# A change to a kernel

A Trainium2 kernel in raw Bass. Each change is traced through the code before it is run; then its result is given, and at the end why.

## The inputs

From the reference program:

~~~python
D_MODEL = 1024
BATCH = 1
SEQ = 256
DEPTH = 2
CTX_LEN = 256
GRID_W = 64
MLA_HEADS = 4
QK_NOPE = 64
QK_ROPE = 32
V_DIM = 64
Q_LORA = 256
KV_LORA = 128
ATTN_W = MLA_HEADS * V_DIM
Q_BLOCK = 128
ROPE_BASE = 10000.0
AXIS_DIM = QK_ROPE // 2
AXIS_FREQS = AXIS_DIM // 2
CONV_W = 256
CONV_K = 31
FOURIER_W = 256
FOURIER_GROUPS = 4
FOURIER_GDIM = FOURIER_W // FOURIER_GROUPS
SGU_W = 256
SGU_GROUPS = 4
SGU_GDIM = SGU_W // SGU_GROUPS
CHUNK = 128
MIX_W = ATTN_W + CONV_W + FOURIER_W + SGU_W
Q_OFF = 0
KV_OFF = Q_OFF + Q_LORA
ROPE_OFF = KV_OFF + KV_LORA
CONV_OFF = ROPE_OFF + QK_ROPE
FOUR_OFF = CONV_OFF + 2 * CONV_W
SGU_OFF = FOUR_OFF + FOURIER_W
GATE_OFF = SGU_OFF + 2 * SGU_W
IN_DIM = GATE_OFF + MIX_W
RMS_EPS = 1e-6
LN_EPS = 1e-5
N_MIX_HEADS = 16
HEAD_DIM = D_MODEL // N_MIX_HEADS
N_HEADS_DIL = 6
DILATED_PAIRS = ((128, 1), (512, 4), (2048, 16))
N_HEADS_DIFF = 4
DIFF_QK_DIM = HEAD_DIM // 2
N_HEADS_SB = 6
D_IN = sum(IN_SIZES)
D_FF = 2816
NORM_EPS = 1e-6
def setup_inputs(seed=0):
    out = dict(first_inputs(seed))
    for name, value in second_inputs(seed + 1).items():
        if name != "x":
            out[name + "_2"] = value
    return out
def setup_inputs(seed=0):
    import zlib
    import numpy as np
    out = dict(_drawn_inputs(seed))
    spreads = {}
    factors = {'ctx': 4.5,
     'b_ada': 3.865,
     'norm_g': 5.325,
     'q_norm_g': 8.0,
     'kv_norm_g': 8.0,
     'conv_b': 8.0,
     'conv_ln_g': 8.0,
     'conv_ln_b': 35.131,
     'b_pw': 25.939,
     'b_fourier': 23.341,
     'sgu_ln_g': 8.0,
     'sgu_ln_b': 8.0,
     'diff_subln_gain_2': 14.577}
    for name, (base, spread) in spreads.items():
        noise = np.random.default_rng([zlib.crc32(name.encode()), seed]).standard_normal(out[name].shape)
        drawn = base * np.exp(spread * noise) if base else spread * noise
        out[name] = __import__('jax').numpy.asarray(drawn.astype(out[name].dtype))
    for name, factor in factors.items():
        out[name] = (out[name] * factor).astype(out[name].dtype)
    return out
~~~

## The kernel

This version passes the check below. Parts that the changes do not touch are left out, as marked.

~~~python
from contextlib import ExitStack
import numpy as np
import concourse.bass as bass
from concourse import mybir
F32 = mybir.dt.float32
F32R = mybir.dt.float32r
ACT = mybir.ActivationFunctionType
ALU = mybir.AluOpType
AXX = mybir.AxisListType.X
P = 128
D = 1024
KD = D // P
T = 256
TT = 512
# ... lines 15 to 20 left out
CONV_K = 31
PAD = CONV_K // 2
CONV_AHEAD = 22
# ... lines 24 to 37 left out
RING = 3
# ... lines 39 to 42 left out
class Marks:
# ... lines 44 to 46 left out
    def sem(self, stage):
        if stage not in self.sems:
            self.sems[stage] = self.ctx.enter_context(self.nc.semaphore(stage))
        return self.sems[stage]
    def done(self, stage, *key):
        s = self.sem(stage)
        self.counts[stage] = self.counts.get(stage, 0) + 1
        self.table[(stage,) + key] = self.counts[stage]
        return s, 1
    def at(self, stage, *key):
        return self.sem(stage), self.table.get((stage,) + key, 1)
# ... lines 58 to 108 left out
    for L in range(2):
# ... lines 110 to 114 left out
PB = projection_banks()
# ... lines 116 to 140 left out
def program(nc, I, out, table):
    ctx = ExitStack()
    with ctx:
# ... lines 144 to 146 left out
        done, at = M.done, M.at
# ... lines 148 to 151 left out
        ring, ring_low = twins("weight_ring", [P, RING, 2048], "weight_ring_low", [P, RING, 2048])
# ... lines 153 to 169 left out
        SG, SGL = twins("gated", [P, KD, TT], "gated_low", [P, KD, TT], first)
        xn_blocks = SG[:, :, :].rearrange("p a b -> p (a b)").rearrange("p (t d) -> p t d", t=4)
        gate_row, hH = twins("gate_rows", [P, 2, 1024], "hT_high", [P, KD, TT], first)
        hT, hL = twins("hT", [P, KD, TT], "hT_low", [P, KD, TT], first)
        FH = sb("first_high", [P, 2, 1024], first, F32R)
        q_tile, QH = twins("query", [P, 4, 512], "first_high_2", [P, 2, 1024], first)
        SGH = hL
# ... lines 177 to 243 left out
        B = [ctx.enter_context(nc.psum_tensor(f"bank{i}", [P, 512], F32)) for i in range(8)]
# ... lines 245 to 257 left out
        base = {}
# ... lines 259 to 270 left out
        WIN = {}
        for L in range(2):
# ... lines 273 to 315 left out
        for L in range(2):
# ... lines 317 to 323 left out
        def slot(n):
            return ring[:, n % RING, :]
        def filled(n):
            return slot_loaded[n % RING], 16 * (n // RING + 1 + sum(m <= n and m % RING == n % RING for m in two_part))
        def cols(n, w=256):
            return slot(n)[:, 0:8 * w].rearrange("p (k n) -> p k n", k=8)
        def rows(n):
            return slot(n).rearrange("p (r n) -> p r n", r=2)
        def step(v, j, per):
            return v if j is None else j * per + v
        def y_out(i, t, hf):
            return (s_used, unit_base[i + 1]) if (t, hf) == (1, 1) else at("y_ready", "site", i, t, hf)
        def unit_source(U):
            n, half, kind = UNITS2[U]
            return cols(n)[:, :, half * P:(half + 1) * P] if kind == "c" else rows(n)[:, half, :]
        def unit_in(W, U):
            w = W[:, U % SPLIT, :]
            return w.rearrange("p (k n) -> p k n", k=8) if UNITS2[U][2] == "c" else w
# ... lines 342 to 366 stand in the diff
            def fill(n, src, w):
                if n - RING in last_unit:
                    sp.wait_ge(s_low, last_unit[n - RING] + 1)
                elif n >= RING:
                    sp.wait_ge(*at(*LAST[n - RING]))
                if n in two_part:
                    for q in range(2):
                        sp.dma_start(cols(n)[:, :, q * P:(q + 1) * P], src[q]).then_inc(slot_loaded[n % RING], 16)
                    return
                dst = cols(n, w) if w else rows(n)
                sp.dma_start(dst, src).then_inc(slot_loaded[n % RING], 16)
# ... lines 378 to 382 left out
            n_first = base[("ffn", 0)]
# ... lines 384 to 387 left out
            def ffn(idx, last_down):
# ... lines 389 to 396 left out
                with sp.Fori(0, FFN_PAIRS - 2) as j:
                    for q, src in enumerate((g, u, d)):
                        n = b0 + 3 + q
                        sp.wait_ge(s_low, j * 6 + (last_unit[n - RING] + 1))
                        s = src[bass.ds(j + 1, 1)]
                        dst = cols(n) if q < 2 else rows(n)
                        sp.dma_start(dst, s.rearrange("i p a n -> p (i a) n")).then_inc(slot_loaded[n % RING], 16)
# ... lines 404 to 425 left out
        def _(pool):
# ... lines 427 to 447 left out
            def layer(L):
# ... lines 449 to 475 left out
                for t in range(nq // P):
                    for n in range(2):
                        if (t, n) in ADDED[L]:
                            continue
                        pool.wait_ge(*at("out_scaled", "b1", L, t, n))
                        x = xt(t)[:, n * 512:(n + 1) * 512]
                        pool.tensor_tensor(x, x, ytmp[:, n, :], ALU.add).then_inc(*done("x_updated", "b1", L, t, n))
# ... lines 483 to 505 left out
        def _(act):
# ... lines 507 to 515 left out
            act.wait_ge(*at("set_up"))
# ... lines 517 to 527 stand in the diff
                A(SGH[:, b, :], SG[:, b, :], ACT.Copy).then_inc(*done("first_high", "branch", b))
            def gate_copy(L, v, hf):
                act.wait_ge(*at("gate_rows", L, v, hf))
                A(GB[:, v, hf * 512:(hf + 1) * 512], B[GATE_BANK[L][v, hf]][:, :], ACT.Copy).then_inc(*done("gate_row_ready", L, v, hf))
# ... lines 532 to 546 left out
            def second_input(part, pairs):
                for q in pairs:
                    chunks, bank = XT2[part][q]
                    act.wait_ge(*at("x_T", "b1", 1, part, q))
                    act.wait_ge(*at("ada_ready", 1, 1))
                    for n, c in enumerate(chunks):
                        A(hT[:, c, part * T:(part + 1) * T], B[bank][:, n * T:(n + 1) * T], ACT.Identity, scale=adag[:, c, part:part + 1], bias=ada[:, 1, c, part:part + 1]).then_inc(*done("hT_ready_act", "b1", 1, part, c))
            def layer(L):
                nq = TT if L == 0 else T
# ... lines 556 to 558 left out
                    ada_copy(*ADA_START[1])
# ... lines 560 to 572 stand in the diff
                    A(hT[:, c, T:TT], B[XB[L][c]][:, T:TT], ACT.Identity, scale=adag[:, c, 1:2], bias=ada[:, L, c, 1:2]).then_inc(*done("hT_ready_act", "b1", L, c))
                    if L == 0:
                        act.wait_ge(*at("hT_ready_act", "b1", 0, c))
                        A(hH[:, c, :], hT[:, c, :], ACT.Copy).then_inc(*done("first_high", "input", c))
# ... lines 577 to 584 stand in the diff
                        act.wait_ge(*at("conv_tap", L - 1, j, CONV_K - 1))
                    else:
                        act.wait_ge(*at("set_up"))
# ... lines 588 to 620 stand in the diff
                A(rq[:, 1, :], B[5][:, :], ACT.Sqrt, bias=eps[:, 0:1], scale=1.0 / 128).then_inc(*done("kv_root", L))
# ... lines 622 to 663 stand in the diff
                        gate_copy(1, 0, hf)
                for h in range(HEADS):
                    act.wait_ge(*at("q_heads", L, h))
                    act.wait_ge(*at("conv_out", L, 1))
                    A(Q[0:NOPE, h, 0:nq], B[h][0:NOPE, 0:nq], ACT.Copy)
                    if L == 0:
                        A(Q[NOPE:QK, h, T:TT], B[h][NOPE:QK, T:TT], ACT.Copy)
                    A(csg[NOPE:QK, h // 2, (h % 2) * T:(h % 2 + 1) * T], B[h][NOPE:QK, 0:T], ACT.Copy).then_inc(*done("q_copied", L, h))
                if L == 0:
                    ada_copy(*ADA_LATER[0])
                for h in range(HEADS):
                    act.wait_ge(*at("k_heads", L, h))
                    act.wait_ge(*at("fourier_tok", L, 1))
                    A(K[0:NOPE, h, :], B[4 + h % 2][0:NOPE, :], ACT.Copy).then_inc(*done("k_copied", L, h))
                if L == 0:
                    ada_copy(*ADA_LATER[1])
                def weights(i):
                    seg, h, par = UNITS[i] + (i % 2,)
                    keys = TT if seg == 0 else T
# ... lines 683 to 685 left out
                def transposed(i):
                    seg, h = UNITS[i]
                    keys = TT if seg == 0 else T
                    for qt in range(2):
                        act.wait_ge(*at("p_T", L, seg, h, qt))
                        A(PT[i % 4][:, 0:keys // P, qt * P:(qt + 1) * P], B[2 + qt if L == 0 else 2][:, 0:keys].rearrange("p (k n) -> p k n", n=P), ACT.Copy).then_inc(*done("pT_ready", L, seg, h, qt))
                UNITS = [(seg, h) for seg in range(nq // T) for h in range(HEADS)]
                weights(0)
                for i in range(len(UNITS)):
                    if i + 1 < len(UNITS):
                        weights(i + 1)
# ... lines 697 to 703 stand in the diff
                        branch_high(2 + 2 * i)
                        branch_high(3 + 2 * i)
# ... lines 706 to 716 stand in the diff
                if U >= SPLIT:
                    act.wait_ge(s_used, step(U - SPLIT + 1, j, 6))
                A(unit_in(WH, U), unit_source(U), ACT.Copy).then_inc(s_high, 1)
# ... lines 720 to 738 left out
            def site_norm(i):
# ... lines 740 to 743 left out
                for c in range(KD):
# ... lines 745 to 748 left out
                    A(HH[:, c, :], B[X_BANK[c]][:, half * T:(half + 1) * T], ACT.Copy, scale=vT[:, 2, R_PRE + 8 * i + c:R_PRE + 8 * i + c + 1]).then_inc(*done("input_high", i, c))
# ... lines 750 to 903 left out
        def _(dve):
            TS, STT, TTn, CP = dve.tensor_scalar, dve.scalar_tensor_tensor, dve.tensor_tensor, dve.tensor_copy
            dve.wait_ge(*at("vec_transposed"))
            CP(vT[:, :, :], B[0][:, 0:384].rearrange("p (b n) -> p b n", b=3)).then_inc(*done("vec_T", 0))
            def scale_rows(site, tiles):
                for t in tiles:
# ... lines 910 to 912 left out
                    if site == ("b1", 1):
                        dve.wait_ge(*(at("y_ready", "b1", 0, 3, 1) if t == 3 else at("wout_used", 0, 3, 0)))
                    TS(XN(t), xt(t), stat[:, 12 + t:13 + t], None, ALU.mult).then_inc(*done("x_scaled", *site, t))
            def biased(m, b0, b1, stage):
                c = 64 * m + 2 * b0
                TTn(ada[:, m, b0:b1, :], B[7][:, c:c + 2 * (b1 - b0)].rearrange("p (b v) -> p b v", v=2), vT[:, m, b0:b1].unsqueeze(2).to_broadcast([P, b1 - b0, 2]), ALU.add).then_inc(*done(stage, m))
            def modulation(L, half):
                ab, lo = "p (a b) v -> p a b v", 4 * half
                if L == 0:
                    dve.wait_ge(*at("ada_T", *ADA_START[1 + 2 * half]))
                elif half == 0:
                    dve.wait_ge(*at("ada_T", 1, 6))
                    biased(0, 16, 24, "gates_biased")
                rows = B[7][:, 64 * L:64 * L + 32].rearrange("p (a b v) -> p a b v", a=2, v=2)[:, :, lo:lo + 4, :]
                bias = vT[:, L, 0:16].rearrange("p (a b) -> p a b", a=2)[:, :, lo:lo + 4].unsqueeze(3).to_broadcast([P, 2, 4, 2])
# ... lines 928 to 936 stand in the diff
            def out_scaled(L, t, hf):
                dve.wait_ge(*at("y_ready", "b1", L, t, hf))
# ... lines 939 to 941 left out
                elif L:
                    dve.wait_ge(*x_half(0, 3, hf))
                TTn(ytmp[:, hf, :], B[YB[L][t, hf]][:, :], GB[:, t // 2, hf * 512:(hf + 1) * 512], ALU.mult).then_inc(*done("out_scaled", "b1", L, t, hf))
                if (t, hf) in ADDED[L]:
                    x = xt(t)[:, hf * 512:(hf + 1) * 512]
                    dve.wait_ge(*at("out_scaled", "b1", L, t, hf))
                    TTn(x, x, ytmp[:, hf, :], ALU.add).then_inc(*done("x_added", L, t, hf))
            def second_input(part, pairs):
                for q in pairs:
                    chunks, bank = XT2[part][q]
                    dve.wait_ge(*at("x_T", "b1", 1, part, q))
                    dve.wait_ge(*at("ada_ready", 1, 1))
                    for n, c in enumerate(chunks):
                        TS(hT[:, c, part * T:(part + 1) * T], B[bank][:, n * T:(n + 1) * T], adag[:, c, part:part + 1], ada[:, 1, c, part:part + 1], ALU.mult, ALU.add).then_inc(*done("hT_ready_dve", "b1", 1, part, c))
            def layer(L):
                nq = TT if L == 0 else T
                nt = nq // P
                if L == 0:
                    scale_rows(("b1", 0), range(4))
# ... lines 961 to 979 stand in the diff
                            dve.wait_ge(*at("hT_ready_act" if q % 2 == 0 else "hT_ready_dve", "b1", 0, q))
                            TTn(hL[:, q, :], hT[:, q, :], hH[:, q, :].bitcast(F32), ALU.subtract).then_inc(*done("first_low", "input", q))
                conv = conv_steps(L)
                def taps(n):
                    for _ in range(n):
# ... lines 985 to 999 stand in the diff
                CP(krot[NOPE:QK, T:TT], B[6][NOPE:QK, T:TT]).then_inc(*done("key_rope", "copied", L))
                TTn(ropet[NOPE:QK, 0:T], B[7][NOPE:QK, 0:T], rsin, ALU.mult).then_inc(*done("key_rope", "sin", L))
# ... lines 1002 to 1015 stand in the diff
                    dve.wait_ge(*at("proj", L, "v", t))
                    dve.bn_stats(stat[:, 44:50], B[PB[L]["v", t]][:, 0:256]).then_inc(*done("v_bn", L, t))
                    CP(VN[:, t, :], B[PB[L]["v", t]][:, 0:256]).then_inc(*done("v_copied", L, t))
# ... lines 1019 to 1028 stand in the diff
                    STT(cacc[:, j, 0:nq], B[4][:, 0:nq], -1.0 / 256, cacc[:, j, 0:nq], ALU.mult, ALU.add).then_inc(*done("conv_centred", L, j))
                dve.wait_ge(*at("q_root", L))
                dve.reciprocal(rq[:, 0, 0:nq], rq[:, 0, 0:nq]).then_inc(*done("inverse", "q", L))
                dve.wait_ge(*at("inverse", "q", L))
# ... lines 1033 to 1040 stand in the diff
                STT(kvp, kvp, vT[:, L, R_KVN:R_KVN + 1], rq[:, 1, :], ALU.mult, ALU.mult).then_inc(*done("kv_latent", L))
                dve.wait_ge(*at("v_root", L))
                dve.reciprocal(stat[:, 40:40 + nt], stat[:, 40:40 + nt]).then_inc(*done("inverse", "v", L))
                dve.wait_ge(*at("inverse", "v", L))
# ... lines 1045 to 1052 stand in the diff
                dve.wait_ge(*at("conv_root", L))
                dve.reciprocal(rq[:, 0, 0:nq], rq[:, 0, 0:nq]).then_inc(*done("inverse", "conv", L))
                dve.wait_ge(*at("inverse", "conv", L))
                for j in range(2):
# ... lines 1057 to 1064 stand in the diff
                    STT(SG[:, 4 + m, 0:nq], B[4 + m][:, 0:nq], vT[:, L, R_BF + m:R_BF + m + 1], SG[:, 4 + m, 0:nq], ALU.add, ALU.mult).then_inc(*done("four_branch", L, m))
# ... lines 1066 to 1068 left out
                for m in range(2):
                    dve.wait_ge(*at("sgu_mixed", L, m))
                    dve.wait_ge(*at("u_gated", L, m))
                    TTn(SG[:, 6 + m, 0:nq], B[4 + m][:, 0:nq], U[:, m, 0:nq], ALU.mult).then_inc(*done("sgu_branch", L, m))
                for j in range(2):
# ... lines 1074 to 1077 left out
                    TTn(qn, qc, rcos.unsqueeze(1).to_broadcast([ROPE, 2, T]), ALU.mult).then_inc(*done("query_rope", "cos", L, j))
# ... lines 1079 to 1081 left out
                    TTn(part, B[j][NOPE:QK, :].rearrange("p (h n) -> p h n", h=2), rsin.unsqueeze(1).to_broadcast([ROPE, 2, T]), ALU.mult).then_inc(*done("query_rope", "sin", L, j))
                    dve.wait_ge(*at("query_rope", "sin", L, j))
                    dve.wait_ge(*at("query_rope", "cos", L, j))
                    TTn(qn, qn, part, ALU.add).then_inc(*done("query_rope", "ready", L, j))
# ... lines 1086 to 1089 left out
                def row_max(i):
                    seg, h, par = UNITS[i] + (i % 2,)
                    for qt in range(2):
                        dve.wait_ge(*at("scores", L, seg, h, qt))
                        dve.reduce_max(stat[:, 16 + 2 * par + qt:17 + 2 * par + qt], B[qt][:, 0:TT if seg == 0 else T], AXX, negate=True).then_inc(*done("neg_max", L, seg, h, qt))
# ... lines 1095 to 1103 left out
                def gated_heads(p):
# ... lines 1105 to 1108 left out
                    TTn(sl, src, sl, ALU.mult).then_inc(*done("attn_ready", L, seg, j))
                row_max(0)
                for i in range(len(UNITS)):
# ... lines 1112 to 1119 left out
                    if L == 0 and i == 5:
# ... lines 1121 to 1134 stand in the diff
                for t in range(nt):
                    for hf in range(2):
                        if (L, t, hf) != (0, 3, 1):
                            out_scaled(L, t, hf)
                        if L == 0 and (t, hf) in ((1, 1), (2, 0)):
                            scale_rows(("b1", 1), [hf ^ 1])
            def conv_steps(L):
                nseg = 2 if L == 0 else 1
                for k in range(CONV_K):
# ... lines 1144 to 1154 left out
            def low(U, j=None):
                dve.wait_ge(s_high, step(turn[U] + 1, j, 6))
                TTn(unit_in(WL, U), unit_source(U), unit_in(WH, U).bitcast(F32), ALU.subtract).then_inc(s_low, 1)
# ... lines 1158 to 1472 left out
        def _(pe):
# ... lines 1474 to 1509 left out
            def three(o, lhs, rhs, start, stop):
                for m, (x, y) in enumerate(((0, 0), (0, 1), (1, 0))):
                    last = mm(o, lhs(x), rhs(y), start=start and m == 0, stop=stop and m == 2, skip_group_check=True)
                return last
# ... lines 1514 to 1520 left out
            def layer(L):
# ... lines 1522 to 1533 left out
                def second_transposes(part, pairs):
                    for q in pairs:
                        chunks, bank = XT2[part][q]
                        for r in hand_over(bank, ("hT_ready_act" if q % 2 == 0 else "hT_ready_dve", "b1", 1, part, chunks[1])):
                            pe.wait_ge(*at(*r))
                    for t in range(2):
                        pe.wait_ge(*at("x_scaled", "b1", 1, 2 * part + t))
                        for q in pairs:
                            chunks, bank = XT2[part][q]
# ... lines 1543 to 1577 left out
                else:
                    for r in hand_over(0):
# ... lines 1580 to 1611 stand in the diff
                    bank = PB[L][name if j is None else key]
                    for r in hand_over(bank, reader):
                        pe.wait_ge(*at(*r))
                    b = B[bank]
                    for k in range(KD):
                        if first:
                            pe.wait_ge(*at("hT_ready_act" if k % 2 == 0 else "hT_ready_dve", "b1", 1, 0, k))
                        if name == "kv":
                            pe.wait_ge(*at("hT_ready_act" if k % 2 == 0 else "hT_ready_dve", "b1", 1, 1, k))
                        last = mm(b[out_rows, 0:ncol], lhs(k), hT[:, k, 0:ncol], start=(k == 0), stop=(k == KD - 1))
                    last.then_inc(*done("proj", L, *key))
                    return last
                def col(n, w, a, m):
                    return lambda k: cols(n, w)[:, k, a:a + m]
# ... lines 1626 to 1638 left out
                def key_rope(n):
# ... lines 1640 to 1649 left out
                    last.then_inc(*done("proj", L, "kr"))
# ... lines 1651 to 1679 left out
                for name, s, rd in (("a", 0, "a_ready"), ("g", 1, "conv_gate_ready"), ("q", 2, "q_part_ready")):
                    n = WIN[L, s]
                    pe.wait_ge(*filled(n))
# ... lines 1683 to 1692 left out
                pe.wait_ge(*filled(n))
# ... lines 1694 to 1698 left out
                for name, s, rd in (("f", 4, "f_ready"), ("u", 5, "u_ready")):
                    n = WIN[L, s]
                    pe.wait_ge(*filled(n))
# ... lines 1702 to 1710 left out
                n = WIN[L, 6]
                pe.wait_ge(*filled(n))
                for t in range(nt):
# ... lines 1714 to 1728 stand in the diff
                    for r in hand_over(6 + t % 2, ("fa_ready", L, t)):
# ... lines 1730 to 1735 left out
                for s in range(4):
                    n = WIN[L, 7 + s]
                    pe.wait_ge(*filled(n))
# ... lines 1739 to 1747 stand in the diff
                                    pe.wait_ge(*at(*r))
                                b = B[6 + m]
                                for sg in range(nq // T):
                                    g = 0
                                    for tl in range(2):
                                        pe.wait_ge(*at("fa_ready", L, 2 * sg + tl))
                                        for cs in range(2):
# ... lines 1755 to 1761 stand in the diff
                                b = B[4 + m]
                                for c in range(2):
# ... lines 1764 to 1770 stand in the diff
                    for r in hand_over(4 + m, ("sgu_branch", L, m)):
# ... lines 1772 to 1829 left out
                def transposes(i, qt):
                    seg, h = UNITS[i]
                    bank = 2 + qt if L == 0 else 2
# ... lines 1833 to 1838 left out
                def weighted(p):
                    seg, j = UNITS[2 * p][0], UNITS[2 * p][1] // 2
                    k0, nk = (0, 4) if seg == 0 else (2, 2)
                    bank, c = (4 + j, 0) if L == 0 else (3, j * T)
# ... lines 1843 to 1847 left out
                    for kt in range(nk):
                        pe.wait_ge(*at("v_heads_ready", L, (k0 + kt) // 2))
                        for q in range(2):
                            h = 2 * j + q
                            last = mm(B[bank][q * 64:(q + 1) * 64, c:c + T], V[:, k0 + kt, h * 64:(h + 1) * 64], PT[(2 * p + q) % 4][:, kt, :], start=(kt == 0), stop=(kt == nk - 1), skip_group_check=True)
                    last.then_inc(*done("attn", L, seg, j))
                def out_banks():
                    for t in range(nt):
                        for hf in range(2):
                            for r in hand_over(YB[L][t, hf], ("out_scaled", "b1", L, t, hf)):
# ... lines 1858 to 1860 left out
                def out_row(s, r):
                    n = base[("wout", L)] + s
                    if r == 0:
                        pe.wait_ge(*filled(n))
# ... lines 1865 to 1873 stand in the diff
                            start = s == 0 and r == 0
                            o, tok, half = B[YB[L][t, hf]][:, :], slice(t * P, (t + 1) * P), slice(hf * 512, (hf + 1) * 512)
                            if L == 0:
                                last = three(o, lambda x: g[x][:, k, tok], lambda y: w[y][:, half], start, final)
                            else:
                                last = mm(o, SG[:, k, tok], rows(n)[:, r, half], start=start, stop=final, skip_group_check=True)
                            if final:
                                last.then_inc(*done("y_ready", "b1", L, t, hf))
                    if not final:
                        last.then_inc(*done("wout_used", L, s, r))
# ... lines 1884 to 2206 left out
    for L in range(2):
# ... lines 2208 to 2218 left out
        I = {n: nc.dram_tensor("in_" + n, v.shape, _mybir.dt.from_np(v.dtype), kind="ExternalInput").ap() for n, v in arrays.items()}
# ... lines 2220 to 2227 left out
~~~

## The check

Each version is built for the chip and then run in the instruction-level simulator with its race detector on. The run must end, and the outputs must be finite and agree with the reference within bounds. A version can fail by a data race, a semaphore race, a deadlock, NaN or inf, wrong values, a read of memory that it has not written, or a refusal by the build. The simulator fills memory that was never written with NaN and refuses most reads of bytes that still belong to an earlier tile.

## Change 1, to the kernel above

~~~diff
--- before.py
+++ after.py
@@ -342,25 +342,25 @@
         def at_slot(m, j=None):
             sem, count = filled(m)
             return sem, step(count, j, 16)
-        FIRST_DONE = [("proj", 0) + e for e in [(n, j) for n in "agq" for j in range(2)] + [("kv",), ("kr",)] + [(n, j) for n in "fu" for j in range(2)] + [("v", 3)] * 2 + [("gate", j) for j in range(8)]]
-        FIRST_DONE += [("wout_used", 0, s, r) for s in range(4) for r in range(2)]
-        def first_slot(u):
-            return WIN[0, u // 2] if u < 22 else base[("wout", 0)] + (u - 22) // 2
-        def first_part(u, ring):
-            w = ring[:, first_slot(u) % RING, :]
+        FIRST_DONE = [[("proj", L) + e for e in [(n, j) for n in "agq" for j in range(2)] + [("kv",), ("kr",)] + [(n, j) for n in "fu" for j in range(2)] + [("v", 3 - 2 * L)] * 2 + [("gate", j) for j in range(8)]] for L in range(2)]
+        FIRST_DONE[0] += [("wout_used", 0, s, r) for s in range(4) for r in range(2)]
+        def first_slot(L, u):
+            return WIN[L, u // 2] if u < 22 else base[("wout", 0)] + (u - 22) // 2
+        def first_part(L, u, ring):
+            w = ring[:, first_slot(L, u) % RING, :]
             if u >= 22:
                 return w[:, (u % 2) * 1024:(u % 2 + 1) * 1024]
             a, m, width = (u % 2 * P, P, 160 if u // 2 == 3 else 256)
             return w[:, 0:8 * width].rearrange("p (k n) -> p k n", k=8)[:, :, a:a + m]
-        def first_raw(u):
-            return first_part(u, ring)
+        def first_raw(L, u):
+            return first_part(L, u, ring)
         def first_high(u):
             w = (FH if u % 4 < 2 else QH)[:, u % 2, :]
             if u >= 22:
                 return w
             return w.rearrange("p (k n) -> p k n", k=KD)
-        def first_low(u):
-            return first_part(u, ring_low)
+        def first_low(L, u):
+            return first_part(L, u, ring_low)
         block = ctx.enter_context(nc.Block())
         @block.sync
         def _(sp):
@@ -517,11 +517,13 @@
             def ada_copy(L, s):
                 act.wait_ge(*at("ada_rows", L, s + 1))
                 A(ada_row[:, ADA_ROW[L, s], :], B[ADA_BANK[L, s]][:, :], ACT.Copy).then_inc(*done("ada_copied", L, s))
-            def split_high(u):
-                act.wait_ge(*filled(first_slot(u)))
-                if u >= 4:
-                    act.wait_ge(*at(*FIRST_DONE[u - 4]))
-                A(first_high(u), first_raw(u), ACT.Copy).then_inc(*done("first_high", "weight", u))
+            def split_high(L, u):
+                act.wait_ge(*filled(first_slot(L, u)))
+                if L and u < 6:
+                    act.wait_ge(*at("y_ready", "b1", 0, 3, 1))
+                elif u >= 4:
+                    act.wait_ge(*at(*FIRST_DONE[L][u - 4]))
+                A(first_high(u), first_raw(L, u), ACT.Copy).then_inc(*done("first_high", "weight", L, u))
             def branch_high(b):
                 for stage in ((("attn_ready", 0, 0, b), ("attn_ready", 0, 1, b)) if b < 2 else ((("conv_branch", "four_branch", "sgu_branch")[b // 2 - 1], 0, b % 2),)):
                     act.wait_ge(*at(*stage))
@@ -560,13 +562,18 @@
                 else:
                     norm(("b1", 1), range(2))
                     second_input(0, (0, 2))
+                    split_high(1, 2)
+                    for c in range(KD):
+                        act.wait_ge(*at("hT_ready_act" if c % 2 == 0 else "hT_ready_dve", "b1", 1, 0, c))
+                        A(hH[:, c, 0:T], hT[:, c, 0:T], ACT.Copy).then_inc(*done("first_high", "second_input", c))
+                    split_high(1, 3)
                     norm(("b1", 1), range(2, 4))
                 for c in range(0, KD, 2) if L == 0 else ():
                     if c == 4:
                         ada_copy(*ADA_START[2])
                         ada_copy(*ADA_START[3])
-                        split_high(0)
-                        split_high(1)
+                        split_high(0, 0)
+                        split_high(0, 1)
                     act.wait_ge(*at("x_T", "b1", L, c))
                     act.wait_ge(*at("ada_ready", L, c // 4))
                     A(hT[:, c, 0:T], B[XB[L][c]][:, 0:T], ACT.Identity, scale=adag[:, c, 0:1], bias=ada[:, L, c, 0:1])
@@ -577,8 +584,8 @@
                         act.wait_ge(*at("hT_ready_dve", "b1", 0, c + 1))
                         A(hH[:, c + 1, :], hT[:, c + 1, :], ACT.Copy).then_inc(*done("first_high", "input", c + 1))
                 if L == 0:
-                    split_high(2)
-                    split_high(3)
+                    split_high(0, 2)
+                    split_high(0, 3)
                 for j in range(2):
                     act.wait_ge(*at("proj", L, "a", j))
                     if L:
@@ -588,33 +595,30 @@
                     src = B[PB[L]["a", j]][:, 0:nq].rearrange("p (s n) -> p s n", n=T)
                     A(CG[:, j, 0:nq // T, PAD:PAD + T], src, ACT.Copy).then_inc(*done("a_ready", L, j))
                     if L == 0:
-                        split_high(4 + j)
+                        split_high(0, 4 + j)
                 if L:
                     second_input(1, (0, 2))
                 for j in range(2):
                     act.wait_ge(*at("proj", L, "g", j))
                     A(csg[:, j, 0:nq], B[PB[L]["g", j]][:, 0:nq], ACT.Sigmoid).then_inc(*done("conv_gate_ready", L, j))
                     if L == 0 and j == 0:
-                        split_high(6)
+                        split_high(0, 6)
                 if L:
                     ada_copy(*ADA_NEXT[0])
                 for j in range(2):
                     act.wait_ge(*at("proj", L, "q", j))
                     A(qp[:, j, 0:nq], B[PB[L]["q", j]][:, 0:nq], ACT.Copy)
                     A(sq[:, j, 0:nq], B[PB[L]["q", j]][:, 0:nq], ACT.Square).then_inc(*done("q_part_ready", L, j))
-                    if L == 0:
-                        split_high(8 + j)
+                    split_high(L, 8 + j)
                 act.wait_ge(*at("proj", L, "kv"))
                 A(kvp, B[PB[L]["kv"]][:, :], ACT.Copy)
                 A(sq[:, 2, :], B[PB[L]["kv"]][:, :], ACT.Square).then_inc(*done("kv_part_ready", L))
-                if L == 0:
-                    split_high(10)
+                split_high(L, 10)
                 act.wait_ge(*at("proj", L, "kr"))
                 A(kpart, B[PB[L]["kr"]][:, :], ACT.Copy).then_inc(*done("kr_part_ready", L))
-                if L == 0:
-                    split_high(11)
-                else:
+                if L:
                     ada_copy(*ADA_NEXT[1])
+                split_high(L, 11)
                 act.wait_ge(*at("q_square_sum", L))
                 A(rq[:, 0, 0:nq], B[4][:, 0:nq], ACT.Sqrt, bias=eps[:, 2:3], scale=float(QK) / 256).then_inc(*done("q_root", L))
                 act.wait_ge(*at("kv_square_sum", L))
@@ -622,42 +626,40 @@
                 for j in range(2):
                     act.wait_ge(*at("proj", L, "f", j))
                     A(fT[:, j, 0:nq], B[PB[L]["f", j]][:, 0:nq], ACT.Copy).then_inc(*done("f_ready", L, j))
-                    if L == 0:
-                        split_high(12 + j)
+                    split_high(L, 12 + j)
                 act.wait_ge(*at("kr_summed", L))
                 for j in range(2):
                     act.wait_ge(*at("proj", L, "u", j))
                     A(U[:, j, 0:nq], B[PB[L]["u", j]][:, 0:nq], ACT.Copy).then_inc(*done("u_ready", L, j))
-                    if L == 0:
-                        split_high(14 + j)
+                    split_high(L, 14 + j)
                 for t in range(nq // P):
                     act.wait_ge(*at("fourier_feat", L, t))
                     A(FA[:, t, :, :], B[6 + t % 2][:, :].rearrange("p (j n) -> p j n", j=2), ACT.Copy).then_inc(*done("fa_ready", L, t))
-                if L == 0:
-                    split_high(16)
-                    split_high(17)
+                split_high(L, 16)
+                split_high(L, 17)
                 def gate_silu(j):
                     act.wait_ge(*at("proj", L, "gate", j))
                     A(SG[:, j, 0:nq], B[PB[L]["gate", j]][:, 0:nq], ACT.Silu).then_inc(*done("sg_ready", L, j))
-                    if L == 0 and j < 4:
-                        split_high(18 + j)
-                gate_silu(0)
+                    if j < 4:
+                        split_high(L, 18 + j)
+                for j in range(3 if L else 1):
+                    gate_silu(j)
                 for j in range(2):
                     act.wait_ge(*at("conv_centred", L, j))
                     A(sq[:, j, 0:nq], cacc[:, j, 0:nq], ACT.Square).then_inc(*done("conv_square", L, j))
-                gate_silu(1)
-                gate_silu(2)
+                for j in range(3, 5) if L else range(1, 3):
+                    gate_silu(j)
                 act.wait_ge(*at("v_aggr", L, nq // P - 1))
                 A(stat[:, 40:40 + nq // P], stat[:, 33:33 + 2 * (nq // P):2], ACT.Sqrt, bias=eps[:, 1:2]).then_inc(*done("v_root", L))
                 act.wait_ge(*at("conv_var", L))
                 act.wait_ge(*at("q_latent", L, 1))
                 A(rq[:, 0, 0:nq], B[5][:, 0:nq], ACT.Sqrt, bias=eps[:, 1:2], scale=1.0 / 256).then_inc(*done("conv_root", L))
-                gate_silu(3)
-                gate_silu(4)
+                for j in range(5, 7) if L else range(3, 5):
+                    gate_silu(j)
                 for q in range(2):
                     act.wait_ge(*at("conv_normalised", L, q))
                     A(csg[:, q, 0:nq], cacc[:, q, 0:nq], ACT.Silu, scale=vT[:, L, R_CLG + q:R_CLG + q + 1], bias=vT[:, L, R_CLB + q:R_CLB + q + 1]).then_inc(*done("conv_act", L, q))
-                for j in range(5, 8):
+                for j in range(7 if L else 5, 8):
                     gate_silu(j)
                 if L:
                     for hf in range(2):
@@ -697,7 +699,7 @@
                     if L == 0 and i + 2 < len(ADA_LATER):
                         ada_copy(*ADA_LATER[i + 2])
                     if L == 0 and i == 7:
-                        split_high(22)
+                        split_high(0, 22)
                         gate_copy(0, 0, 0)
                     transposed(i)
                     if L == 0 and i < 3:
@@ -706,11 +708,11 @@
                 if L == 0:
                     for v, hf in ((0, 1), (1, 0), (1, 1)):
                         gate_copy(0, v, hf)
-                    split_high(23)
+                    split_high(0, 23)
                     branch_high(0)
                     branch_high(1)
                     for u in range(24, 30):
-                        split_high(u)
+                        split_high(0, u)
                     A(stat[:, 60:61], eps[:, 0:1], ACT.Sqrt)
             def high(U, j=None):
                 act.wait_ge(*at_slot(UNITS2[U][0], j))
@@ -928,9 +930,9 @@
                 TTn(ada[:, L, 0:16, :].rearrange(ab, a=2)[:, :, lo:lo + 4, :], rows, bias, ALU.add).then_inc(*done("ada_biased", L, half))
                 dve.wait_ge(*at("ada_biased", L, half))
                 STT(adag[:, lo:lo + 4, :], ada[:, L, 8 + lo:12 + lo, :], 1.0, vT[:, L, R_NORM + lo:R_NORM + lo + 4].unsqueeze(2).to_broadcast([P, 4, 2]), ALU.add, ALU.mult).then_inc(*done("ada_ready", L, half))
-            def split_low(u):
-                dve.wait_ge(*at("first_high", "weight", u))
-                TTn(first_low(u), first_raw(u), first_high(u).bitcast(F32), ALU.subtract).then_inc(*done("first_low", "weight", u))
+            def split_low(L, u):
+                dve.wait_ge(*at("first_high", "weight", L, u))
+                TTn(first_low(L, u), first_raw(L, u), first_high(u).bitcast(F32), ALU.subtract).then_inc(*done("first_low", "weight", L, u))
             def branch_low(b):
                 dve.wait_ge(*at("first_high", "branch", b))
                 TTn(SGL[:, b, :], SG[:, b, :], SGH[:, b, :].bitcast(F32), ALU.subtract).then_inc(*done("first_low", "branch", b))
@@ -961,19 +963,24 @@
                     modulation(0, 0)
                 else:
                     second_input(0, (1, 3))
+                    split_low(1, 2)
+                    for c in range(KD):
+                        dve.wait_ge(*at("first_high", "second_input", c))
+                        TTn(hH[:, c, T:TT], hT[:, c, 0:T], hH[:, c, 0:T].bitcast(F32), ALU.subtract).then_inc(*done("first_low", "second_input", c))
+                    split_low(1, 3)
                     out_scaled(0, 3, 1)
                     scale_rows(("b1", 1), range(2, 4))
                     second_input(1, (1, 3))
                 for c in range(1, KD, 2) if L == 0 else ():
                     if L == 0 and c == 5:
                         modulation(0, 1)
-                        split_low(0)
+                        split_low(0, 0)
                     dve.wait_ge(*at("ada_ready", L, c // 4))
                     dve.wait_ge(*at("x_T", "b1", L, c))
                     TS(hT[:, c, 0:T], B[XB[L][c]][:, 0:T], adag[:, c, 0:1], ada[:, L, c, 0:1], ALU.mult, ALU.add)
                     TS(hT[:, c, T:TT], B[XB[L][c]][:, T:TT], adag[:, c, 1:2], ada[:, L, c, 1:2], ALU.mult, ALU.add).then_inc(*done("hT_ready_dve", "b1", L, c))
                     if L == 0 and c == 5:
-                        split_low(1)
+                        split_low(0, 1)
                     if L == 0:
                         for q in (c - 1, c):
                             dve.wait_ge(*at("first_high", "input", q))
@@ -985,15 +992,13 @@
                         next(conv, None)
                 if L == 0:
                     for u in range(2, 7):
-                        split_low(u)
-                    for n, u in ((3, 8), (3, 9), (3, 10), (0, 11), (4, 12), (4, 13)):
-                        taps(n)
-                        split_low(u)
-                else:
-                    taps(CONV_AHEAD - 4)
-                    dve.wait_ge(*at("ada_T", 1, 10))
-                    biased(1, 16, 24, "gates_biased")
-                    taps(4)
+                        split_low(0, u)
+                for n, u in ((3, 8), (3, 9), (3, 10), (0, 11), (4, 12), (4, 13)):
+                    taps(n)
+                    if L and u == 12:
+                        dve.wait_ge(*at("ada_T", 1, 10))
+                        biased(1, 16, 24, "gates_biased")
+                    split_low(L, u)
                 dve.wait_ge(M.sem("base_loaded"), 64)
                 dve.wait_ge(*at("kr_summed", L))
                 TTn(krot[NOPE:QK, 0:T], B[6][NOPE:QK, 0:T], rcos, ALU.mult).then_inc(*done("key_rope", "cos", L))
@@ -1002,14 +1007,11 @@
                 dve.wait_ge(*at("key_rope", "cos", L))
                 dve.wait_ge(*at("key_rope", "sin", L))
                 TTn(krot[NOPE:QK, 0:T], krot[NOPE:QK, 0:T], ropet[NOPE:QK, 0:T], ALU.add).then_inc(*done("key_rope", "ready", L))
-                if L == 0:
-                    taps(4)
-                    split_low(14)
-                    taps(3)
-                    split_low(15)
-                    taps(4)
-                else:
-                    taps(CONV_K)
+                taps(4)
+                split_low(L, 14)
+                taps(3)
+                split_low(L, 15)
+                taps(4)
                 dve.wait_ge(*at("ws_transposed", L))
                 CP(wsT, B[5][:, :].rearrange("p (g n) -> p g n", g=4)).then_inc(*done("wsT_ready", L))
                 for t in range(nt):
@@ -1019,10 +1021,9 @@
                     dve.wait_ge(*at("v_bn", L, t))
                     dve.bn_aggr(stat[:, 32 + 2 * t:34 + 2 * t], stat[:, 44:50]).then_inc(*done("v_aggr", L, t))
                     dve.wait_ge(*at("v_aggr", L, t))
-                if L == 0:
-                    taps(CONV_K)
-                    split_low(16)
-                    split_low(17)
+                taps(CONV_K)
+                split_low(L, 16)
+                split_low(L, 17)
                 dve.wait_ge(*at("conv_mean", L))
                 for j in range(2):
                     dve.wait_ge(*at("conv_tap", L, j, CONV_K - 1))
@@ -1033,8 +1034,7 @@
                 for j in range(2):
                     dve.wait_ge(*at("q_part_ready", L, j))
                     STT(qp[:, j, 0:nq], qp[:, j, 0:nq], vT[:, L, R_QN + j:R_QN + j + 1], rq[:, 0, 0:nq], ALU.mult, ALU.mult).then_inc(*done("q_latent", L, j))
-                if L == 0:
-                    split_low(18)
+                split_low(L, 18)
                 dve.wait_ge(*at("kv_root", L))
                 dve.reciprocal(rq[:, 1, :], rq[:, 1, :]).then_inc(*done("inverse", "kv", L))
                 dve.wait_ge(*at("inverse", "kv", L))
@@ -1045,8 +1045,8 @@
                 for t in range(nt):
                     dve.wait_ge(*at("v_copied", L, t))
                     TS(VN[:, t, :], VN[:, t, :], stat[:, 32 + 2 * t:33 + 2 * t], stat[:, 40 + t:41 + t], ALU.subtract, ALU.mult).then_inc(*done("v_normalised", L, t))
-                if L == 0:
-                    split_low(19)
+                for u in range(19, 22 if L else 20):
+                    split_low(L, u)
                 for m in range(2):
                     dve.wait_ge(*at("fourier_tok", L, m))
                     CP(f_mix[:, m, 0:nq], B[6 + m][:, 0:nq]).then_inc(*done("f_mixed", L, m))
@@ -1057,8 +1057,8 @@
                     dve.wait_ge(*at("conv_square", L, j))
                     TTn(cacc[:, j, 0:nq], cacc[:, j, 0:nq], rq[:, 0, 0:nq], ALU.mult).then_inc(*done("conv_normalised", L, j))
                 if L == 0:
-                    split_low(20)
-                    split_low(21)
+                    split_low(0, 20)
+                    split_low(0, 21)
                 for m in range(2):
                     dve.wait_ge(*at("fourier_out", L, m))
                     dve.wait_ge(*at("sg_ready", L, 4 + m))
@@ -1121,14 +1121,14 @@
                         modulation(1, 0)
                         modulation(1, 1)
                 if L == 0:
-                    split_low(22)
+                    split_low(0, 22)
                 gated_heads(len(UNITS) // 2 - 1)
                 if L == 0:
-                    split_low(23)
+                    split_low(0, 23)
                     branch_low(0)
                     branch_low(1)
                     for u in range(24, 30):
-                        split_low(u)
+                        split_low(0, u)
                 if L:
                     for unit in range(EARLY):
                         low(unit)
@@ -1580,32 +1580,34 @@
                         pe.wait_ge(*at(*r))
                     warm(2)
                     second_transposes(0, range(4))
-                hs = (hH, hL)
+                hs = (hH, hL) if L == 0 else (hH[:, :, 0:T], hH[:, :, T:TT])
                 def project_split(name, j, u, reader):
                     key = (name,) if j is None else (name, j)
-                    bank = PB[0][name if j is None else key]
+                    bank = PB[L][name if j is None else key]
                     for r in hand_over(bank, reader):
                         pe.wait_ge(*at(*r))
-                    pe.wait_ge(*at("first_low", "weight", u))
-                    w = (first_high(u), first_low(u))
+                    pe.wait_ge(*at("first_low", "weight", L, u))
+                    w = (first_high(u), first_low(L, u))
                     for k in range(KD):
-                        last = three(B[bank][:, :], lambda x: w[x][:, k, :], lambda y: hs[y][:, k, :], k == 0, k == KD - 1)
-                    last.then_inc(*done("proj", 0, *key))
+                        if L and u == 2:
+                            pe.wait_ge(*at("first_low", "second_input", k))
+                        last = three(B[bank][:, 0:nq], lambda x: w[x][:, k, :], lambda y: hs[y][:, k, :], k == 0, k == KD - 1)
+                    last.then_inc(*done("proj", L, *key))
                 def first_two():
                     for j in range(2):
                         for r in hand_over(PB[0]["a", j], ("a_ready", 0, j)):
                             pe.wait_ge(*at(*r))
-                    w = [(first_high(j), first_low(j)) for j in range(2)]
+                    w = [(first_high(j), first_low(0, j)) for j in range(2)]
                     for k, j in [(k, j) for ks in (range(0, 4), range(4, 6), range(6, 8)) for j in range(2) for k in ks]:
                         if k == 0:
-                            pe.wait_ge(*at("first_low", "weight", j))
+                            pe.wait_ge(*at("first_low", "weight", 0, j))
                         if j == 0:
                             pe.wait_ge(*at("first_low", "input", k))
                         last = three(B[PB[0]["a", j]][:, :], lambda x: w[j][x][:, k, :], lambda y: hs[y][:, k, :], k == 0, k == KD - 1)
                         if k == KD - 1:
                             last.then_inc(*done("proj", 0, "a", j))
                 def project(name, j, n, lhs, out_rows, ncol, reader, first=False):
-                    if L == 0:
+                    if L == 0 or name not in ("a", "q", "kv"):
                         project_split(name, j, {"g": 2, "q": 4, "kv": 6, "f": 8, "u": 10, "gate": 14}[name] + (j or 0), reader)
                         return
                     key = (name,) if j is None else (name, j)
@@ -1714,15 +1716,11 @@
                     for r in hand_over(PB[L]["v", t], ("v_copied", L, t)):
                         pe.wait_ge(*at(*r))
                     b = B[PB[L]["v", t]]
-                    if L == 0:
-                        pe.wait_ge(*at("first_low", "weight", 13))
-                        w = (FH[:, 0:2, :].rearrange("p u (k n) -> p k u n", k=KD), ring_low[:, n % RING, :].rearrange("p (k u n) -> p k u n", k=KD, u=2))
-                        o = b[:, 0:256].rearrange("p (u n) -> p u n", u=2)
+                    pe.wait_ge(*at("first_low", "weight", L, 13))
+                    w = (FH[:, 0:2, :].rearrange("p u (k n) -> p k u n", k=KD), ring_low[:, n % RING, :].rearrange("p (k u n) -> p k u n", k=KD, u=2))
+                    o = b[:, 0:256].rearrange("p (u n) -> p u n", u=2)
                     for k in range(KD):
-                        if L == 0:
-                            last = three(o, lambda x: hs[x][:, k, t * P:(t + 1) * P], lambda y: w[y][:, k], k == 0, k == KD - 1)
-                        else:
-                            last = mm(b[:, 0:256], hT[:, k, t * P:(t + 1) * P], cols(n)[:, k, :], start=(k == 0), stop=(k == KD - 1))
+                        last = three(o, lambda x: hs[x][:, k, t * P:(t + 1) * P], lambda y: w[y][:, k], k == 0, k == KD - 1)
                     last.then_inc(*done("proj", L, "v", t))
                 pe.wait_ge(M.sem("base_loaded"), 64)
                 for t in range(nt):
@@ -1739,9 +1737,9 @@
                     for q in range(2):
                         j = 2 * s + q
                         project("gate", j, n, col(n, 256, q * P, P), allp, nq, ("sg_ready", L, j))
-                        if j == 0:
+                        if j == 2 * L:
                             conv_mean()
-                        if j == 2:
+                        if j == 2 + 2 * L:
                             conv_var()
                             for m in range(2):
                                 for r in hand_over(6 + m, ("f_mixed", L, m)):
@@ -1755,7 +1753,7 @@
                                             last = mm(b[:, sg * T:(sg + 1) * T], FA[:, 2 * sg + tl, m, cs * P:(cs + 1) * P], dft_n[:, cs, tl, :], start=(g == 0), stop=(g == 3))
                                             g += 1
                                 last.then_inc(*done("fourier_tok", L, m))
-                        if j == 4:
+                        if j == 4 + 2 * L:
                             for m in range(2):
                                 for r in hand_over(4 + m, ("four_branch", L, m)):
                                     pe.wait_ge(*at(*r))
@@ -1764,7 +1762,7 @@
                                     pe.wait_ge(*at("f_mixed", L, c))
                                     last = mm(b[:, 0:nq], w_fo[:, c, m * P:(m + 1) * P], f_mix[:, c, 0:nq], start=(c == 0), stop=(c == 1))
                                 last.then_inc(*done("fourier_out", L, m))
-                        if j == 6:
+                        if j == 6 + L:
                             conv_out()
                 pe.wait_ge(*at("wsT_ready", L))
                 for m in range(2):
@@ -1865,9 +1863,9 @@
                     k = 2 * WOUT_ORDER[L][s] + r
                     if L == 0:
                         u = 22 + 2 * s + r
-                        pe.wait_ge(*at("first_low", "weight", u))
+                        pe.wait_ge(*at("first_low", "weight", 0, u))
                         pe.wait_ge(*at("first_low", "branch", k))
-                        g, w = (SGH, SGL), (first_high(u), first_low(u))
+                        g, w = (SGH, SGL), (first_high(u), first_low(0, u))
                     for t in range(nt):
                         for hf in range(2):
                             final = s == 3 and r == 1
~~~

### Trace

1. Hunks in order.
 - Helpers: `FIRST_DONE`, `first_slot`, `first_part`, `first_raw` and `first_low` gain a layer; the layer 1 list uses `("v", 1)`.
 - Scalar: `split_high(L, u)`; for L=1, u<6 waits `y_ready b1 0 3 1`.
 - Scalar: layer 1 writes `hH[:, c, 0:T]` and units 2 and 3 before `norm(("b1", 1), range(2, 4))`.
 - Scalar: layer 1 splits 8 to 21; the silu order changes.
 - Vector: `split_low(L, u)`; layer 1 writes `hH[:, c, T:TT]` before `out_scaled(0, 3, 1)`; taps, the bias and the low splits are regrouped.
 - Tensor: `hs` for layer 1; g, f, u, v, gate use three-pass products; a, q, kv stay plain; the mean, variance and Fourier positions shift.
 - Apart from the one that moves `conv_out()` from after gate 6 to after gate 7 in layer 1, the remaining hunks only add the layer argument.

2. Do the slot and unit numbers agree? g is u=2,3 (slot `WIN[1,1]`), kv/kr are 6,7, f 8,9, u 10,11, v 12,13, gates 14..21 (slots 7..10). `first_slot(1, 21)` is `WIN[1,10]`, the last gate slot. The list index u-4 gives: 8 waits q0, 10 waits kv, 12 waits f0, 14 waits u0, 16 waits v tile 1, 18 waits gate 0, 21 waits gate 3. With nt=2, v tile 1 is the final v tile. These agree.

3. Can a high buffer be overwritten while read? `FH[0]` holds 8, 12, 16, 20; each reuse waits the projection of its predecessor. `QH[0]` holds 2, 10, 14, 18; 10 waits kv, which is later than g0 on the tensor queue. Matmuls complete in program order according to the Trainium skill's TensorE page. Layer 0's units 28 and 29 in `FH` are finished before q0. `QH` is the twin of `q_tile`; layer 0's last use precedes `y_ready b1 0 3 1`, and Q is rewritten in layer 1 only after `conv_out`, which now follows gate 7. Closed.

4. The low half is written in the ring twin over the raw half. Can the scalar engine still read raw? `split_low` waits `("first_high", "weight", L, u)` first, and the tensor engine waits `first_low`. For v both units 12 and 13 are needed; the wait on 13 covers 12 because the vector queue is FIFO. Closed.

5. Does the layer 1 gate sequence lock? The scalar engine performs silu 0,1,2, then squares. The mean stands after gate 2, and gates 2 and 3 need lows 16 and 17, issued before `conv_mean` is awaited. Gate 4 needs low 18, issued after centring and the q latent; its high was made after silu 0. The variance stands after gate 4 and awaits the squares, issued before silu 3. Low 19 needs `v_root`, which the scalar engine reaches after silu 4, without needing gate 5. Lows 20 and 21 have highs made after silus 2 and 3. Gate 6 then leads to `fourier_out`, gate 7 to `conv_out`, and silu 7 follows the convolution activations. No cycle appears in the printed waits; the banks in `PB` and `hand_over` are left out.

6. Does the earlier bias lock? It stands after 13 taps and awaits `ada_T 1 10`; `ada_copy(*ADA_NEXT[1])` comes ahead of split 11. The tensor position of that transpose is left out, so nothing is shown against it.

7. Who owns the bytes of `hH` in layer 1? The line is `gate_row, hH = twins("gate_rows", [P, 2, 1024], "hT_high", [P, KD, TT], first)`. The in-place pattern `TTn(hL[:, q, :], hT[:, q, :], ...)` and the ring's pattern show that twins are two views of the same bytes. `gate_row` covers floats 0..2047 of a partition; `hH[:, c, :]` covers 512c..512c+511, so c=0..3 overlay it.

8. Which operand is `gate_row`? `gate_copy` writes `GB[:, v, hf * 512:(hf + 1) * 512]` and marks `gate_row_ready`. GB has exactly extents 2 by 1024. The assignment of GB is left out, but the tensor name, extents and mark all fit GB being this view. Its layer 0 copies also come late, after the high inputs are finished with, which suits the overlay.

9. Are layer 0 gates still needed? The layer 0 vector loop skips `(0, 3, 1)`. Layer 1 issues, in order: `second_input(0, (1, 3))`, `split_low(1, 2)`, eight input-low writes, `split_low(1, 3)`, then `out_scaled(0, 3, 1)`. The last reads `GB[:, 3 // 2, 512:1024]`, that is floats 1536..2047, exactly `hH[:, 3, :]`.

10. By hand: c=0 writes floats 0..255 and 256..511; c=3 writes high to 1536..1791 and low to 1792..2047; c=7 writes 3584..4095, past GB. The c=3 scalar write precedes the vector wait on `("first_high", "second_input", 3)`, and the low write precedes `out_scaled` on the same queue. So every schedule overwrites the whole gate segment before its last reader.

11. Is it instead an unordered pair? The scalar write is ordered before the later read by the `first_high` wait. For c=2 (floats 1024..1279, read by `out_scaled(0, 3, 0)`), the scalar engine already waited `hT_ready_dve ... 1` at c=1, and that vector instruction follows those reads on a FIFO queue. c=0 and 1 fall on gate row 0, whose readers precede the scaling of tiles 0 and 1. These are ordered, so the stale use is a value fault.

12. Effect: `ytmp` for tile 3, channels 512..1023, becomes y times high or low parts of a modulated input instead of y times the gate. It is added into x, then normalised, then passed to `second_input(1, ...)` and the kv projection for the last 128 context tokens. The numbers stay finite. Layer 1 attends over those keys, so the output moves.

13. Weighing: the splits, reuse waits and gate order close on printed lines. The clobbered gate segment is certain on every schedule if GB is the `gate_rows` view, which the names and sizes support. The forecast is finite but wrong output; the residual doubt is the unprinted GB definition and bank tables.

Verdict before the run: it gives wrong values (chance of passing: 23 in 100).

### Result

The version failed with a data race.

~~~text
RaceCondition: Single-core race (core 0)
READ(gate_rows) without proper synchronization with prior op WRITE(hT_high) which is DVE instruction #247, but this READ is only synchronized with DVE instructions through #242.
Prior Instruction I-3076 : DVE TensorTensor wait:S[first_high]>=50 out=[dt.float32r@hT_high_set+1792:[[4096, 128], [1, 256]]] in=[dt.float32@hT_set+1536:[[4096, 128], [1, 256]], dt.float32@hT_high_set+1536:[[4096, 128], [1, 256]]] op=AluOpType.subtract  update:S[first_low]++1
Current Instruction I-3090 : DVE TensorTensor wait:S[x_updated]>=4 out=[dt.float32@scaled_out_set+512:[[1024, 128], [1, 512]]] in=[dt.float32@bank7_set:[[512, 128], [1, 512]], dt.float32@gate_rows_set+1536:[[2048, 128], [1, 512]]] op=AluOpType.mult  update:S[out_scaled]++1
~~~

## Trying a fix

Steps 9 and 10 found it: DVE #247 wrote `hT_high` float 1792, inside the `gate_rows` read from 1536 by `out_scaled(0, 3, 1)`, synchronised only through #242. A repair must read the gates first and hold both engines' writes until then.

~~~diff
--- before.py
+++ after.py
@@ -564,4 +564,5 @@
                     second_input(0, (0, 2))
                     split_high(1, 2)
+                    act.wait_ge(*at("out_scaled", "b1", 0, 3, 1))
                     for c in range(KD):
                         act.wait_ge(*at("hT_ready_act" if c % 2 == 0 else "hT_ready_dve", "b1", 1, 0, c))
@@ -964,4 +965,5 @@
                 else:
                     second_input(0, (1, 3))
+                    out_scaled(0, 3, 1)
                     split_low(1, 2)
                     for c in range(KD):
@@ -969,5 +971,4 @@
                         TTn(hH[:, c, T:TT], hT[:, c, 0:T], hH[:, c, 0:T].bitcast(F32), ALU.subtract).then_inc(*done("first_low", "second_input", c))
                     split_low(1, 3)
-                    out_scaled(0, 3, 1)
                     scale_rows(("b1", 1), range(2, 4))
                     second_input(1, (1, 3))
~~~

The scalar wait covers every earlier gate read, since `out_scaled` counts rise in vector order; each low write then inherits it through `first_high`. No wait cycle shows: `out_scaled(0, 3, 1)` needs `y_ready`, which `split_high(1, 2)` already awaits, and it regains its old place after `second_input(0, (1, 3))`. The remaining risk is a second fault in layer 1's regrouped taps, bias wait or bank order, part of which is unprinted. Chance of passing: 77 in 100.

The patched version passed the check.

The run confirms that with `out_scaled(0, 3, 1)` moved up and the scalar wait added, the check passes; it tested the two together, and the patched version was not run on a chip. The patch cures the fault and keeps the split of layer 1. The wait stands before the whole loop, so the copies for c=0 to 2, which do not touch floats 1536 to 2047, lose their freedom to precede that gate read; those for c=4 to 7 stand behind c=3 in the scalar queue in any case. The try names only the `y_ready` wait of `out_scaled`. Lines 939 to 941 of it are left out, and the message shows a further wait on `x_updated`, so that no cycle lies there rests on the run.

## Why change 1 failed

The rule that decides the report is that queue order on the vector engine does not count as completion. It comes from the message, and the Trainium skill's VectorE page agrees that a same-engine read after write needs a semaphore. Only the tensor engine awaits `("first_low", "second_input", 3)`.

Before the change layer 1 wrote nothing to `hH` ahead of this gate read, so the shared bytes were safe. A wait on the low write would have been no cure, since the gate would already be lost.

A chip would be harmed too (not run): by the code the scalar copy for c=3 always lands before the gate is read, whatever the timing of the vector writes.

The trace in hindsight. Steps 7 to 10 found the right bytes, instructions and placement, and the message confirms that the two names share storage. Step 10 then rested on "the low write precedes `out_scaled` on the same queue", so its claim that every schedule overwrites the whole gate segment is shown only for the scalar half, floats 1536 to 1791. Step 11 examined only the scalar writes, yet closed with "These are ordered, so the stale use is a value fault." It took vector issue order as completion for a write followed by a read. The kernel itself shows the rule: `dve.wait_ge(*at("query_rope", "sin", L, j))` stands before a vector instruction that reads what the vector engine just wrote.

Step 13 therefore ranked wrong values first. The clobber it described is real, but the race detector stops the run at the gate read, before any output is compared. The wrong values themselves were not seen in a run. Its confidence that the splits, reuse waits and gate order close fits the pass of the patched version.

To carry over. When a change reuses a buffer through a twin name while an old reader is still to come, check both whether the contents survive and whether each overlapping write, same-engine ones included, is ordered against that reader by a wait or an explicit drain, direct or through a chain; if that order is missing, the race is reported before the values are compared.
